# A change to a kernel

A Trainium2 kernel in raw Bass. Each change is traced through the code before it is run; then its result is given, and at the end why.

## The inputs

From the reference program:

~~~python
D_MODEL = 1024
BATCH = 1
SEQ = 256
DEPTH = 2
SSM_GROUP = 16
SSM_GROUPS = 32
SSM_WIDTH = SSM_GROUP * SSM_GROUPS
SSM_STATE = 64
N_HEADS = 8
HEAD_DIM = 64
V_DIM = 2 * HEAD_DIM
QK_WIDTH = N_HEADS * 2 * HEAD_DIM
ATTN_WIDTH = N_HEADS * V_DIM
Q_BLOCK = 128
ROPE_THETA = 10000.0
IN_COLS = SSM_WIDTH + 2 * QK_WIDTH + ATTN_WIDTH + 2 * D_MODEL
SPLITS = [SSM_WIDTH,
          SSM_WIDTH + QK_WIDTH,
          SSM_WIDTH + 2 * QK_WIDTH,
          SSM_WIDTH + 2 * QK_WIDTH + ATTN_WIDTH,
          SSM_WIDTH + 2 * QK_WIDTH + ATTN_WIDTH + D_MODEL]
D_FF = 2816
N_EXPERTS = 8
TOP_K = 2
N_DENSE = (DEPTH + 1) // 2
N_MOE = DEPTH // 2
EPS = 1e-6
SUBLN_EPS = 1e-5
kernel_name = 'hybrid_s5_diffattn_moe_trunk'
~~~

The reference program's inputs, by name, type and shape:

~~~text
x: float32 [1, 256, 1024]
positions: int32 [1, 256]
mix_norm: float32 [2, 1024]
w_in: float32 [2, 1024, 5632]
ssm_lambda_re: float32 [2, 32, 64]
ssm_lambda_im: float32 [2, 32, 64]
ssm_log_dt: float32 [2, 32]
ssm_b_re: float32 [2, 32, 64, 16]
ssm_b_im: float32 [2, 32, 64, 16]
ssm_c_re: float32 [2, 32, 16, 64]
ssm_c_im: float32 [2, 32, 16, 64]
ssm_d: float32 [2, 32, 16]
w_glu: float32 [2, 512, 512]
b_glu: float32 [2, 512]
lambda_q1: float32 [2, 64]
lambda_k1: float32 [2, 64]
lambda_q2: float32 [2, 64]
lambda_k2: float32 [2, 64]
subln: float32 [2, 128]
w_proj_ssm: float32 [2, 512, 1024]
w_proj_attn: float32 [2, 1024, 1024]
w_out: float32 [2, 1024, 1024]
ffn_norm: float32 [2, 1024]
dense_w_gate: float32 [1, 1024, 2816]
dense_w_up: float32 [1, 1024, 2816]
dense_w_down: float32 [1, 2816, 1024]
router_w: float32 [1, 1024, 8]
moe_w_gate: float32 [1, 8, 1024, 2816]
moe_w_up: float32 [1, 8, 1024, 2816]
moe_w_down: float32 [1, 8, 2816, 1024]
final_norm: float32 [1024]
~~~

## The kernel

This version passes the check below. Parts that the changes do not touch are left out, as marked.

~~~python
import math
from contextlib import ExitStack
import numpy as np
import concourse.bass as bass
from concourse import mybir
F32 = mybir.dt.float32
F32R = mybir.dt.float32r
BF16 = mybir.dt.bfloat16
I32 = mybir.dt.int32
U32 = mybir.dt.uint32
ALU = mybir.AluOpType
ACT = mybir.ActivationFunctionType
AX_X = mybir.AxisListType.X
P = 128
SEQ, D, DEPTH = 256, 1024, 2
NT = SEQ // P
KD = D // P
GROUPS, GCH, STATE = 32, 16, 64
PAIRS = GROUPS * STATE // P
SSM_W = GROUPS * GCH
CT = SSM_W // P
CHUNKS = PAIRS // 2
HEADS, HD = 8, 64
SCALE = HD ** -0.5
FF, EXPERTS = 2816, 8
FB = 256
NJ = FF // FB
EPS, SUB_EPS = 1e-6, 1e-5
DOUBLINGS = [1 << n for n in range(8)]
PROLOGUE = 0
NEG = -1.0e30
MAX_ROUNDS = EXPERTS + 3
TWO_PI_HI, TWO_PI_MID = 6.28125, 0.0019350051879882812
TWO_PI_LO = 2 * math.pi - TWO_PI_HI - TWO_PI_MID
ROUND = 12582912.0
PI_IN = 3.1415925
SLOT = 2048
SEG = 33
NRAW, NW, AHEAD = 4, 3, 2
RAW_POS = [i % 4 if i < 24 else (i - 24) % 3 for i in range(SEG)]
RAW_USES = [RAW_POS.count(p) for p in range(NRAW)]
GROUP_BLOCK = 512
BLOCK_COUNT = 18
U_BLOCK, GLU, PS0, PA0, WO0 = 0, 11, 12, 13, 16
PAIR_OF = [0, 1, 0, 1, 0, 1, 0, 0, 0, 0, 0, 0, 0, 1, 0, 1, 0, 1]
LATE_SLOTS = [(11, 0, 1), (13, 0, 2), (12, 0, 1), (13, 1, 2), (14, 0, 1), (15, 0, 2), (15, 1, 2),
              (16, 0, 2), (17, 0, 2), (16, 1, 2), (17, 1, 2)]
EVAC_BY_ACT = {0, 5, 6, 7, 8, 9, 10, 11}
ACCA_L = 2 * len(EVAC_BY_ACT)
ACCV_L = 2 * (BLOCK_COUNT - len(EVAC_BY_ACT))
def slot_block(i):
    if i < 22:
        return i // 2, i % 2, 2
    return LATE_SLOTS[i - 22]
GELU_FROM = {9: 0, 13: 1, 17: 2, 21: 3}
GELU_TO = {10: 0, 14: 1, 18: 2, 21: 3}
def block_column(b):
    return ((b - PS0) // 2 if b < WO0 else b - WO0) * 512
def lam_init(l):
    return 0.8 - 0.6 * math.exp(-0.3 * l)
FFN_SLOTS = [("g", 0), ("u", 0)]
# ... lines 62 to 64 left out
FFN_AT = {what: i for i, what in enumerate(FFN_SLOTS)}
ROUND_SLOTS = [("g", 0), ("u", 0), ("g", 1), ("u", 1)]
# ... lines 67 to 69 left out
ROUND_AT = {what: i for i, what in enumerate(ROUND_SLOTS)}
SCATTER_BANKS = [2, 3, 7, 2]
NR, RAHEAD = 5, 3
LOADED = NR + RAHEAD
ROUND_POS = [i % 5 if i < 25 else (i - 25) % 4 for i in range(SEG)]
ROUND_USES = [ROUND_POS.count(p) for p in range(NR)]
COLUMN_ARRAYS = [
# ... lines 77 to 84 left out
COL_AT = {n: sum(k for _, k, _ in COLUMN_ARRAYS[:i]) for i, (n, _, _) in enumerate(COLUMN_ARRAYS)}
COLUMNS = sum(k for _, k, _ in COLUMN_ARRAYS)
def before_in(pos, i):
    for back in range(i - 1, i - 1 - SEG, -1):
        if pos[back % SEG] == pos[i]:
            return back
def mixer_mid(s):
    todo = []
    if s in (6, 8, 10, 12):
        todo.append(("qkT", (s - 4) // 2))
    if 0 <= s - 15 < HEADS:
        todo.append(("scores", s - 15))
    if 0 <= s - 16 < HEADS:
        todo.append(("wT", s - 16))
    return todo
# ... lines 100 to 112 left out
TR = []
for _l in range(DEPTH):
# ... lines 115 to 119 left out
            if _w in ("qkT", "mT"):
                TR += [(_l, _w, 2 * _h), (_l, _w, 2 * _h + 1)]
    TR += [(_l, "h2", g) for g in range(4)]
    TR += [(_l, "act", j) for j in range(NJ)] if _l == 0 else [(1, "logitsT", 0), (1, "logits", 0), (1, "places", 0),
                                                                    (1, "hs", 0), (1, "hs", 1)]
TR_AT = {what: n for n, what in enumerate(TR)}
ROUND_TR = ["ST"] + [f"act{j}" for j in range(NJ - 1)] + ["hs0", f"act{NJ - 1}", "hs1"]
def trunk(nc, t):
    ctx = ExitStack()
    with ctx:
        here = [(nc.sbuf_base + 63) // 64 * 64]
        def at(name, shape, dt, addr):
            return nc.alloc_sbuf_tensor_at(name, list(shape), dt, offset=addr)
        def size(shape, dt):
            n = 2 if dt == BF16 else 4
            for s in shape[1:]:
                n *= s
            return (n + 31) // 32 * 32
        def sb(name, shape, dt=F32):
            a = here[0]
            here[0] += size(shape, dt)
            return at(name, shape, dt, a)
        def room(nbytes):
            a = here[0]
            here[0] += nbytes
            return a
        def sem(name):
            return ctx.enter_context(nc.semaphore(name))
        x = sb("x_tok", [P, NT, D])
        hTh = sb("hT_hi", [P, KD, SEQ], F32R)
        hTl = sb("hT_lo", [P, KD, SEQ], F32R)
# ... lines 151 to 160 left out
        def column(name, k, **split):
            inner = " ".join(split)
            return cols[:, COL_AT[name]:COL_AT[name] + k].rearrange(f"p ({inner} k) -> p {inner} k", **split)
# ... lines 164 to 190 left out
        a_q, a_k, a_v = room(8192), room(8192), room(8192)
        a_u, a_yh, a_yl = room(4096), room(4096), room(4096)
# ... lines 193 to 225 left out
        Bst = sb("s5_b", [P, 2, CT, P])
        Cre = sb("s5_c_re", [P, PAIRS, 32])
        Cin = sb("s5_c_nim", [P, PAIRS, 32])
        act_t = at("act_tok", [P, NT, FB], F32, a_q)
        sg = at("silu_g", [P, NT, FB], F32, a_q + 2048)
        aTh = at("actT_hi", [P, 2, SEQ], F32R, a_q + 4096)
        aTl = at("actT_lo", [P, 2, SEQ], F32R, a_q + 6144)
        hsh = at("hsT_hi", [P, KD, P], F32R, a_k)
        hsl = at("hsT_lo", [P, KD, P], F32R, a_k + 4096)
        bTh = at("eactT_hi", [P, 2, 2, P], F32R, a_yl)
# ... lines 236 to 240 left out
        S = at("select", [P, NT, P], F32, a_att)
        ST = at("selectT", [P, SEQ], F32, a_att + 1024)
# ... lines 243 to 245 left out
        def rt(name, shape, dt=F32):
            a = mp[0]
            mp[0] += size(shape, dt)
            return at(name, shape, dt, a)
# ... lines 250 to 265 left out
        M = rt("chosen", [P, NT, 8])
# ... lines 267 to 285 left out
        def su(name, shape, dt=F32):
            a = sp_[0]
            sp_[0] += size(shape, dt)
            return at(name, shape, dt, a)
# ... lines 290 to 309 left out
        PS = ctx.enter_context(nc.psum_tensor("psum", [P, 8, 512], F32))
        def bank(b):
            return PS[:, b, :]
        s_raw = [sem(f"raw_landed{p}") for p in range(NR)]
        s_hi, s_lo, s_used = sem("w_hi_ready"), sem("w_lo_ready"), sem("w_used")
# ... lines 315 to 321 left out
        s_tr, s_thi, s_trf = sem("tr_written"), sem("tr_hi_taken"), sem("tr_free")
# ... lines 323 to 328 left out
        s_sc, s_nb, s_ex, s_w = sem("scores_written"), sem("exp_bias_ready"), sem("exp_ready"), sem("attn_w_ready")
        s_osq, s_ors, s_on = sem("o_squared"), sem("o_rstd_ready"), sem("o_normed")
        s_m = sem("m_ready")
        s_gu, s_sg, s_act = sem("gate_up_written"), sem("silu_ready"), sem("act_ready")
        s_lg, s_route = sem("exp_second_ready"), sem("routed")
        s_M = sem("choices_ready")
        s_rwh, s_rwl = sem("router_w_hi_ready"), sem("router_w_lo_ready")
        s_S, s_ysb, s_scat, s_scatv = sem("select_ready"), sem("y_copied"), sem("scattered"), sem("scatter_taken")
        s_fin = sem("out_ready")
        R_TR = len(ROUND_TR)
        TR0 = len(TR)
        USED_MIX, USED_FFN = 15, 2 * NJ
        GU0 = NT * NJ
        def used(seg, i, r=None):
            if seg in (0, 2):
                blk, h, n = slot_block(i)
                if h == n - 1:
                    return s_acc, 2 * (BLOCK_COUNT * (seg // 2) + blk + 1)
                mine = sum(1 for k in range(i + 1) if slot_block(k)[1] != slot_block(k)[2] - 1)
                return s_used, (0 if seg == 0 else USED_MIX + USED_FFN) + mine
            slots = FFN_SLOTS if seg == 1 else ROUND_SLOTS
            kind, j = slots[i]
            if kind == "u":
                return s_gu, NT * (j + 1) if seg == 1 else r * NJ + (GU0 + j + 1)
            mine = sum(1 for k in range(i + 1) if slots[k][0] != "u")
            if seg == 1:
                return s_used, USED_MIX + mine
            return s_used, r * USED_FFN + (2 * USED_MIX + USED_FFN + mine)
        def nslot(seg, i, r=None):
            return seg * SEG + i if seg < 3 else r * SEG + (3 * SEG + i)
        def raw_of(seg, i):
            p = (RAW_POS if seg < 3 else ROUND_POS)[i]
            return raw[:, p, :] if p < NRAW else rawx[:, 0, :]
        def split_of(seg, i):
            p = i % NW if seg < 3 else ROUND_POS[i]
            if p < NW:
                return wh[:, p, :], wl[:, p, :]
            return whx[p - NW][:, 0, :], wlx[p - NW][:, 0, :]
        def landed(seg, i, r=None):
            if seg < 3:
                p = RAW_POS[i]
                return s_raw[p], 16 * (seg * RAW_USES[p] + RAW_POS[:i + 1].count(p))
            p = ROUND_POS[i]
            n = (3 * RAW_USES[p] if p < NRAW else 0) + ROUND_POS[:i + 1].count(p)
            return s_raw[p], r * (16 * ROUND_USES[p]) + 16 * n
        def act_split(act, seg, i, r=None, ahead=False):
# ... lines 375 to 386 left out
            elif seg == 3 or i < NW:
                if seg:
                    act.wait_ge(*used(seg - 1, i - NW + SEG))
            else:
                act.wait_ge(*used(seg, i - NW))
            nc.scalar.activation(split_of(seg, i)[0], raw_of(seg, i), ACT.Copy).then_inc(s_hi, 1)
        def dve_split(dve, seg, i, r=None, ahead=False):
            dve.wait_ge(s_hi, nslot(seg, i + (SEG + 1 if ahead else 1), r))
            h, l_ = split_of(seg, i)
            nc.vector.tensor_tensor(l_, raw_of(seg, i), h.bitcast(F32), ALU.subtract).then_inc(s_lo, 1)
        def split_ahead(split, eng, seg, i):
            if i + AHEAD < SEG:
                split(eng, seg, i + AHEAD)
            elif seg < 2:
                split(eng, seg + 1, i + AHEAD - SEG)
        def parts(seg, i, k):
            return [a.rearrange("p (k n) -> p k n", k=k) for a in split_of(seg, i)]
        def round_split(split, eng, i, r):
            n = i + RAHEAD
            split(eng, 3, n % SEG, r, ahead=n >= SEG)
        class Own:
            def __init__(self, eng, s):
                self.eng, self.s, self.n, self.r, self.per = eng, s, 0, None, 0
            def do(self, ins):
                ins.then_inc(self.s, 1)
                self.n += 1
            def settle(self):
                if self.r is None:
                    self.eng.wait_ge(self.s, self.n)
                else:
                    self.eng.wait_ge(self.s, self.r * self.per + self.n)
# ... lines 418 to 421 left out
            def load(seg, i, src, r=None, ahead=False):
                if seg < 3:
                    before = seg * SEG + before_in(RAW_POS, i)
                    if before >= 0:
                        sp.wait_ge(s_lo, before + 1)
                elif r is PROLOGUE:
                    sp.wait_ge(s_lo, 3 * SEG + before_in(RAW_POS, i) + 1)
                else:
                    sp.wait_ge(s_lo, nslot(3, before_in(ROUND_POS, i) + (SEG + 1 if ahead else 1), r))
                sp.dma_start(raw_of(seg, i), src).then_inc(landed(seg, i, 0)[0], 16)
            sp.dma_start(x[:, :, :], t["x"].rearrange("(t p) d -> p t d", p=P)).then_inc(s_x0, 16)
            def load_s5(l):
                sp.dma_start(Bst[:, :, :, :], t["s5_b"][l]).then_inc(s_b, 16)
                sp.dma_start(Craw[:, :, :, :], t["s5_c"][l]).then_inc(s_c, 16)
# ... lines 436 to 444 left out
            def round_src(i, e):
                return stream[bass.ds(e * SEG + (3 * SEG + i), 1), :, :].rearrange("o p n -> (o p) n")
# ... lines 447 to 452 left out
            def load_round(r, ahead):
                e = sp.value_load(eI[0:1, bass.ds(r, 1)], min_val=0, max_val=EXPERTS - 1)
                for i in range(LOADED, SEG):
                    load(3, i, round_src(i, e), r)
                e = sp.value_load(eI[0:1, bass.ds(r + 1, 1)], min_val=0, max_val=EXPERTS - 1)
                for i in range(ahead):
                    load(3, i, round_src(i, e), r, ahead=True)
# ... lines 460 to 467 left out
        def start_turns(e, own, l, p0, w):
            T = tab[:, p0:p0 + 8]
            own.do(e.memset(T[:, :, 0, 0:1], 1.0))
            own.do(e.memset(T[:, :, 1, 0:1], 0.0))
            own.do(e.tensor_copy(w[:, :, 0:1], s5c[:, l, p0:p0 + 8].rearrange("p (q o) -> p q o", o=1)))
            own.do(e.tensor_copy(w[:, :, 1:2], s5s[:, l, p0:p0 + 8].rearrange("p (q o) -> p q o", o=1)))
            own.settle()
        def double_turns(e, own, p0, w, tmp, n):
            T = tab[:, p0:p0 + 8]
# ... lines 477 to 497 left out
        def _(pool):
# ... lines 499 to 509 left out
            def rms_power(n, m, src, dst, k, scale, eps, got, tell):
                pool.wait_ge(got, n)
                own.do(nc.gpsimd.tensor_scalar(m[:, 0:k], src[:, 0:k], scale, eps, ALU.mult, ALU.add))
                own.settle()
                nc.gpsimd.tensor_tensor(dst[:, 0:k], m[:, 0:k], mhalf[:, 0:k], ALU.pow).then_inc(tell, 1)
            rms_power(1, mean, stat, rstd, NT, 1.0 / D, EPS, s_ss, s_rstd)
            for l in range(DEPTH):
# ... lines 517 to 525 left out
                for s in range(SEG):
                    if 4 <= s < 12:
                        q = s % 2
                        pool.wait_ge(s_accV, ACCV_L * l + s - 3)
                        A = ropeA if q == 0 else ropeC
# ... lines 531 to 559 left out
        def _(act):
# ... lines 561 to 564 left out
            def norm_sums(row_tile=None):
                for q in range(NT):
                    if row_tile:
                        row_tile(q)
                    i = nc.scalar.activation(outsq[:, q, :], x[:, q, :], ACT.Square, accum_out=stat[:, q:q + 1])
                    if q == NT - 1:
                        i.then_inc(s_ss, 1)
# ... lines 572 to 579 left out
            NA = NT * 32
# ... lines 581 to 586 left out
            def norm_hi(l, which):
                for g in range(4):
                    n = TR_AT[l, ("h1", "h2")[which], g]
                    act.wait_ge(s_tr, n + 1)
                    for kk in range(2):
                        k = 2 * g + kk
                        i = nc.scalar.activation(hTh[:, k, :], bank(4 + n % 2)[:, kk * 256:(kk + 1) * 256], ACT.Copy,
                                                 scale=gains[:, which, l, k:k + 1])
                        if kk:
                            i.then_inc(s_thi, 1)
            for l in range(DEPTH):
# ... lines 598 to 600 left out
                for s in range(SEG):
# ... lines 602 to 652 left out
                    if s in (6, 8, 10, 12):
                        b = (s - 4) // 2
                        dst = qT if b < 3 else kT
                        for q in range(NT):
# ... lines 657 to 659 left out
                            nc.scalar.activation(dst[:, h0:h0 + 4, q * P:(q + 1) * P],
                                                 bank(4 + n % 2).rearrange("p (h n) -> p h n", h=4), ACT.Copy).then_inc(s_trf, 1)
                    if 0 <= s - 15 < HEADS:
                        h = s - 15
                        act.wait_ge(s_nb, HEADS * l + h + 1)
                        if h:
                            act.wait_ge(s_tr, TR_AT[l, "wT", h - 1] + 1)
                        for q in range(NT):
                            n, off = (q + 1) * P, q * P
# ... lines 669 to 677 left out
                    if s in (28, 30):
                        for g in (s - 28, s - 27):
                            n = TR_AT[l, "mT", g]
                            act.wait_ge(s_tr, n + 1)
                            nc.scalar.activation(hTh[:, 2 * g:2 * g + 2, :],
                                                 bank(4 + n % 2).rearrange("p (k n) -> p k n", k=2), ACT.Copy,
# ... lines 684 to 689 left out
                if l == 0:
                    for j in range(NJ):
                        if j < NJ - 1:
                            split_ahead(act_split, act, 1, FFN_AT["g", j + 1] - AHEAD)
                            split_ahead(act_split, act, 1, FFN_AT["u", j + 1] - AHEAD)
                        for q in range(NT):
                            act.wait_ge(s_gu, NT * j + q + 1)
                            nc.scalar.activation(sg[:, q, :], bank(6 + q)[:, 0:FB], ACT.Silu).then_inc(s_sg, 1)
                        split_ahead(act_split, act, 1, FFN_AT["d", j] - AHEAD)
                        n = TR_AT[0, "act", j]
                        act.wait_ge(s_tr, n + 1)
                        nc.scalar.activation(aTh[:, :, :], bank(4 + n % 2).rearrange("p (k n) -> p k n", k=2),
                                             ACT.Copy).then_inc(s_thi, 1)
                    for i in range(SEG - AHEAD, SEG):
                        split_ahead(act_split, act, 1, i)
# ... lines 705 to 710 left out
            def hs_hi(b, g):
                for kk in range(4):
                    k = 4 * g + kk
                    i = nc.scalar.activation(hsh[:, k, :], b[:, kk * P:(kk + 1) * P], ACT.Copy,
                                             scale=gains[:, 1, 1, k:k + 1])
                i.then_inc(s_thi, 1)
            act.wait_ge(s_lg, 1)
            nc.scalar.activation(den[:, :], ex2[:, :], ACT.Exp).then_inc(s_lg, 1)
            for g in range(2):
                n = TR_AT[1, "hs", g]
                act.wait_ge(s_tr, n + 1)
                hs_hi(bank(4 + n % 2), g)
            act.wait_ge(s_route, 1)
            rounds = act.value_load(rI[0:1, 0:1], min_val=EXPERTS, max_val=MAX_ROUNDS)
            with act.Fori(0, rounds) as r:
                def written(name):
                    n = TR0 + ROUND_TR.index(name)
                    act.wait_ge(s_tr, r * R_TR + (n + 1))
                    return bank(4 + n % 2)
                def act_hi(j):
                    b = written(f"act{j}")
                    nc.scalar.activation(bTh[:, j % 2], b[:, 0:256].rearrange("p (k n) -> p k n", k=2),
                                         ACT.Copy).then_inc(s_thi, 1)
                for i in range(SEG):
# ... lines 735 to 741 left out
                    if kind == "u":
                        if j:
                            act_hi(j - 1) if j < NJ - 1 else None
                        act.wait_ge(s_gu, r * NJ + (GU0 + j + 1))
                        if j:
                            act.wait_ge(s_act, r * NJ + (GU0 + j))
                        nc.scalar.activation(sg[:, 0, :], bank(6 + j % 2)[:, 0:FB], ACT.Silu).then_inc(s_sg, 1)
                        if j == NJ - 1:
                            act_hi(j - 1)
                            hs_hi(written("hs0"), 0)
                            round_split(act_split, act, i, r)
                act.wait_ge(s_used, r * USED_FFN + (2 * USED_MIX + 2 * USED_FFN))
                for c in range(2):
                    nc.scalar.activation(ysb[:, c * 512:(c + 1) * 512], bank(c), ACT.Copy).then_inc(s_ysb, 1)
# ... lines 756 to 758 left out
        def _(dve):
            own = Own(dve, s_dve)
            V = nc.vector
            def norm(n):
                dve.wait_ge(s_rstd, n)
                for q in range(NT):
                    i = V.tensor_scalar(xn[:, q, :], x[:, q, :], rstd[:, q:q + 1], None, ALU.mult)
                i.then_inc(s_xn, 1)
# ... lines 767 to 774 left out
            NA = NT * 32
# ... lines 776 to 832 left out
            def scale_c(l):
                dve.wait_ge(s_c, 16 * (l + 1))
                fr = s5fr[:, l, :].rearrange("p (q o) -> p q o", o=1).to_broadcast([P, PAIRS, GCH])
                fi = s5fi[:, l, :].rearrange("p (q o) -> p q o", o=1).to_broadcast([P, PAIRS, GCH])
                own.do(V.tensor_tensor(Ctmp[:, 0], Craw[:, 0], fr, ALU.mult))
                own.do(V.tensor_tensor(Ctmp[:, 1], Craw[:, 1], fi, ALU.mult))
                own.settle()
                for g in range(2):
                    a, b = slice(g * 64, g * 64 + 64), slice(g * 16, g * 16 + 16)
                    own.do(V.tensor_tensor(Cre[a, :, b], Ctmp[a, 0], Ctmp[a, 1], ALU.subtract))
                own.settle()
                own.do(V.tensor_tensor(Ctmp[:, 0], Craw[:, 0], fi, ALU.mult))
                own.do(V.tensor_tensor(Ctmp[:, 1], Craw[:, 1], fr, ALU.mult))
                own.settle()
                own.do(V.tensor_scalar(Ctmp[:, 0], Ctmp[:, 0], -1.0, None, ALU.mult))
                own.settle()
                for g in range(2):
                    a, b = slice(g * 64, g * 64 + 64), slice(g * 16, g * 16 + 16)
                    i = V.tensor_tensor(Cin[a, :, b], Ctmp[a, 0], Ctmp[a, 1], ALU.subtract)
                    if g:
                        i.then_inc(s_prep, 1)
            thi = [0]
            def lo_of(dst, src, hi, scale, last=True):
                i = V.scalar_tensor_tensor(dst, src, scale, hi.bitcast(F32), ALU.mult, ALU.subtract)
                if last:
                    i.then_inc(s_trf, 1)
            def norm_lo(l, which):
                for g in range(4):
                    n = TR_AT[l, ("h1", "h2")[which], g]
                    thi[0] += 1
                    dve.wait_ge(s_thi, thi[0])
                    for kk in range(2):
                        k = 2 * g + kk
                        lo_of(hTl[:, k, :], bank(4 + n % 2)[:, kk * 256:(kk + 1) * 256], hTh[:, k, :],
                              gains[:, which, l, k:k + 1], last=bool(kk))
            def rope(l, b, q):
# ... lines 869 to 875 left out
                A = ropeA if q == 0 else ropeC
# ... lines 877 to 887 left out
            def out_block(l, b):
                pair, cs = PAIR_OF[b], slice(block_column(b), block_column(b) + 512)
                for q in range(NT):
                    dve.wait_ge(s_acc, 2 * (BLOCK_COUNT * l + b) + q + 1)
                    src = bank(2 * pair + q)
                    if b < WO0:
                        g_ = gs if b in (PS0, PS0 + 2) else ga
                        i = V.scalar_tensor_tensor(g_[:, q, cs], g_[:, q, cs], 1.0, src, ALU.add, ALU.mult)
                    else:
                        i = V.tensor_tensor(x[:, q, cs], x[:, q, cs], src, ALU.add)
                    i.then_inc(s_accV, 1)
                    accv[0] += 1
            def turns(ns):
                for n in ns:
                    double_turns(V, own, 0, wpow, tabt, n)
# ... lines 903 to 907 left out
            for l in range(DEPTH):
# ... lines 909 to 911 left out
                for s in range(SEG):
# ... lines 913 to 986 left out
                    if 0 <= s - 3 < PAIRS:
# ... lines 988 to 994 left out
                        R_, I_ = rr[:, b, p % 2, :], ri[:, b, p % 2, :]
# ... lines 996 to 1017 left out
                    if s == 23:
# ... lines 1019 to 1022 left out
                        V.scalar_tensor_tensor(ySl[:, :, :].rearrange("p c n -> p (c n)"), uT[:, :, :].rearrange("p c n -> p (c n)"), 0.25,
                                               ySh[:, :, :].rearrange("p c n -> p (c n)").bitcast(F32), ALU.mult,
                                               ALU.subtract).then_inc(s_ygl, 1)
                    if l or s >= 3:
                        split_ahead(dve_split, dve, seg, s)
# ... lines 1028 to 1045 left out
                if l == 0:
                    for j in range(NJ):
                        if j < NJ - 1:
                            split_ahead(dve_split, dve, 1, FFN_AT["g", j + 1] - AHEAD)
                            split_ahead(dve_split, dve, 1, FFN_AT["u", j + 1] - AHEAD)
                        for q in range(NT):
                            dve.wait_ge(s_sg, NT * j + q + 1)
                            V.tensor_tensor(act_t[:, q, :], sg[:, q, :], bank(6 + q)[:, FB:2 * FB],
                                            ALU.mult).then_inc(s_act, 1)
                        split_ahead(dve_split, dve, 1, FFN_AT["d", j] - AHEAD)
                        if j == 1:
                            scale_c(1)
                            start_turns(V, own, 1, 0, wpow)
                        if 2 <= j < 10:
                            turns(DOUBLINGS[j - 2:j - 1])
                        n = TR_AT[0, "act", j]
                        thi[0] += 1
                        dve.wait_ge(s_thi, thi[0])
                        V.tensor_tensor(aTl[:, :, :].rearrange("p k n -> p (k n)"), bank(4 + n % 2),
                                        aTh[:, :, :].rearrange("p k n -> p (k n)").bitcast(F32),
                                        ALU.subtract).then_inc(s_trf, 1)
                    for i in range(SEG - AHEAD, SEG):
                        split_ahead(dve_split, dve, 1, i)
                    dve.wait_ge(s_used, USED_MIX + USED_FFN)
                    for q in range(NT):
                        for c in range(2):
# ... lines 1072 to 1076 left out
            dve.wait_ge(s_rwh, 1)
            V.tensor_tensor(rwl[:, :, :], rw[:, :, :], rwh[:, :, :].bitcast(F32), ALU.subtract).then_inc(s_rwl, 1)
            dve_split(dve, 3, 0, PROLOGUE)
            def select():
                own.settle()
                for q in range(NT):
                    i = V.tensor_scalar(S[:, q, :], iota128[:, :], pcol[:, q:q + 1], None, ALU.is_equal)
                    if q:
                        i.then_inc(s_S, 1)
                    else:
                        own.do(i)
            n = TR_AT[1, "logitsT", 0]
            dve.wait_ge(s_tr, n + 1)
            V.tensor_copy(lgT[0:EXPERTS, :], bank(4 + n % 2)[0:EXPERTS, 0:SEQ]).then_inc(s_trf, 1)
            n = TR_AT[1, "logits", 0]
            dve.wait_ge(s_tr, n + 1)
            V.tensor_copy(lg[:, :, :], bank(4 + n % 2)[:, 0:16].rearrange("p (t e) -> p t e", t=NT)).then_inc(s_trf, 1)
            dve.wait_ge(s_trf, n + 1)
            for q in range(NT):
                own.do(V.max(top[:, q, :], lg[:, q, :]))
# ... lines 1097 to 1100 left out
            own.do(V.tensor_copy(topf[:, :, :], topi[:, :, :]))
            V.tensor_tensor(ex2[:, :], top[:, :, 1], top[:, :, 0], ALU.subtract).then_inc(s_lg, 1)
            own.settle()
            dve.wait_ge(s_const, 2)
# ... lines 1105 to 1166 left out
            def hs_lo(b, g):
                for kk in range(4):
                    k = 4 * g + kk
                    lo_of(hsl[:, k, :], b[:, kk * P:(kk + 1) * P], hsh[:, k, :],
                          gains[:, 1, 1, k:k + 1], last=(kk == 3))
# ... lines 1172 to 1180 left out
            with dve.Fori(0, rounds) as r:
                own.r = r
                his = [0]
                def hi_taken(name):
                    his[0] += 1
                    dve.wait_ge(s_thi, r * (2 + NJ) + (THI0 + his[0]))
                    return bank(4 + (TR0 + ROUND_TR.index(name)) % 2)
                def act_lo(j):
                    b = hi_taken(f"act{j}")
                    V.tensor_tensor(bTl[:, j % 2].rearrange("p k n -> p (k n)"), b[:, 0:256],
                                    bTh[:, j % 2].rearrange("p k n -> p (k n)").bitcast(F32),
                                    ALU.subtract).then_inc(s_trf, 1)
                own.do(V.tensor_copy(gcol[:, :], gateR[:, :, bass.ds(r, 1)].rearrange("p t o -> p (t o)")))
                for i in range(SEG):
# ... lines 1195 to 1201 left out
                    if i == 0:
                        n = TR0 + ROUND_TR.index("ST")
                        dve.wait_ge(s_tr, r * R_TR + (n + 1))
                        V.tensor_copy(ST[:, :], bank(4 + n % 2)[:, 0:256]).then_inc(s_trf, 1)
                    if i == SEG // 2:
                        own.do(V.tensor_copy(pcol[:, :], placeR[:, :, bass.ds(r + 1, 1)].rearrange("p t o -> p (t o)")))
                        select()
                    if kind == "u":
                        if j and j < NJ - 1:
                            act_lo(j - 1)
                        dve.wait_ge(s_sg, r * NJ + (GU0 + j + 1))
                        if j == NJ - 1:
                            dve.wait_ge(s_tr, r * R_TR + (TR0 + ROUND_TR.index(f"act{j - 1}") + 1))
                        V.tensor_tensor(act_t[:, 0, :], sg[:, 0, :], bank(6 + j % 2)[:, FB:2 * FB], ALU.mult).then_inc(s_act, 1)
                        if j == NJ - 1:
                            act_lo(j - 1)
                            hs_lo(hi_taken("hs0"), 0)
# ... lines 1219 to 1233 left out
        def _(pe):
            mm = nc.tensor.matmul
            def mm3(out, lh, ll, rh, rl, start, stop):
                mm(out, lh, rh, start=start, stop=False)
                mm(out, ll, rh, start=False, stop=False)
                return mm(out, lh, rl, start=False, stop=stop)
            def tr_bank(n):
                if n >= 2:
                    pe.wait_ge(s_trf, n - 1)
                return bank(4 + n % 2)
            def tr_bank_r(r, name):
                n = TR0 + ROUND_TR.index(name)
                pe.wait_ge(s_trf, r * R_TR + (n - 1))
                return bank(4 + n % 2)
            def transposes(dst, srcs):
                for k, s in enumerate(srcs):
                    i = nc.tensor.transpose(dst[:, k * P:(k + 1) * P], s, ident[:, :])
                i.then_inc(s_tr, 1)
            def to_T(l, name, src):
                for g in range(4):
                    transposes(tr_bank(TR_AT[l, name, g]),
                               [src[:, q, k * P:(k + 1) * P] for k in (2 * g, 2 * g + 1) for q in range(NT)])
# ... lines 1256 to 1323 left out
            def acc_free(l, b, q=1):
                if b in EVAC_BY_ACT:
                    pe.wait_ge(s_accA, ACCA_L * l + 2 * sum(1 for k in range(b) if k in EVAC_BY_ACT) + q + 1)
                else:
                    pe.wait_ge(s_accV, ACCV_L * l + 2 * sum(1 for k in range(b) if k not in EVAC_BY_ACT) + q + 1)
            pe.wait_ge(s_const, 1)
            for l in range(DEPTH):
# ... lines 1331 to 1333 left out
                for s in range(SEG):
# ... lines 1335 to 1353 left out
                    H, L = parts(seg, s, 4)
                    if blk in (U_BLOCK, GLU):
                        ah, al = (hTh, hTl) if blk == U_BLOCK else (ySh, ySl)
                        for c in range(CT):
# ... lines 1358 to 1369 left out
                            elif h < nh - 1 and c == CT - 1:
                                i.then_inc(s_used, 1)
                    else:
                        ah, al = ((ySh, ySl) if blk in (PS0, PS0 + 2) else (yBh, yBl) if blk in (PA0, PA0 + 2)
                                  else (hTh, hTl))
                        for q in range(NT):
# ... lines 1376 to 1387 left out
                            elif q == NT - 1:
                                i.then_inc(s_used, 1)
                    between(l, mixer_tail(s))
                pe.wait_ge(s_xn, 2 + 3 * l)
                to_T(l, "h2", xn)
                if l:
                    pe.wait_ge(s_trf, TR_AT[l, "h2", 3] + 1)
                if l == 0:
                    def turn2(j):
                        b = tr_bank(TR_AT[0, "act", j])
                        pe.wait_ge(s_act, NT * (j + 1))
                        transposes(b, [act_t[:, q, k * P:(k + 1) * P] for k in range(2) for q in range(NT)])
                    def gate_up2(j):
                        ig, iu = FFN_AT["g", j], FFN_AT["u", j]
                        for q in range(NT):
                            if q and j:
                                turn2(j - 1)
                            tk = slice(q * P, (q + 1) * P)
                            if j:
                                pe.wait_ge(s_act, NT * (j - 1) + q + 1)
                            for n, i_ in enumerate((ig, iu)):
                                if q == 0:
                                    pe.wait_ge(s_lo, nslot(1, i_) + 1)
                                H, L = parts(1, i_, KD)
                                for k in range(KD):
                                    if (j, q, n, k % 2) == (0, 0, 0, 0):
                                        pe.wait_ge(s_trf, TR_AT[0, "h2", k // 2] + 1)
                                    i = mm3(bank(6 + q)[:, n * FB:(n + 1) * FB], hTh[:, k, tk], hTl[:, k, tk],
                                            H[:, k, :], L[:, k, :], start=(k == 0 and n == 0), stop=(k == KD - 1 and n == 1))
                                if n == 0 and q == NT - 1:
                                    i.then_inc(s_used, 1)
                            i.then_inc(s_gu, 1)
                    gate_up2(0)
                    for j in range(NJ):
                        if j < NJ - 1:
                            gate_up2(j + 1)
                        if j == NJ - 1:
                            turn2(j)
                        i_ = FFN_AT["d", j]
                        pe.wait_ge(s_trf, TR_AT[0, "act", j] + 1)
                        pe.wait_ge(s_lo, nslot(1, i_) + 1)
                        H, L = parts(1, i_, 2)
                        for q in range(NT):
                            for c in range(2):
                                for k in range(2):
                                    i = mm3(bank(2 * q + c), aTh[:, k, q * P:(q + 1) * P], aTl[:, k, q * P:(q + 1) * P],
                                            H[:, k, c * 512:(c + 1) * 512], L[:, k, c * 512:(c + 1) * 512],
                                            start=(j == 0 and k == 0), stop=(j == NJ - 1 and k == 1))
                        i.then_inc(s_used, 1)
            pe.wait_ge(s_rwl, 1)
            b = tr_bank(TR_AT[1, "logitsT", 0])
            for k in range(KD):
                i = mm3(b[0:EXPERTS, 0:SEQ], rwh[:, k, :], rwl[:, k, :], hTh[:, k, :], hTl[:, k, :],
                        start=(k == 0), stop=(k == KD - 1))
            i.then_inc(s_tr, 1)
            b = tr_bank(TR_AT[1, "logits", 0])
            pe.wait_ge(s_trf, TR_AT[1, "logitsT", 0] + 1)
            for q in range(NT):
                i = nc.tensor.transpose(b[:, q * 8:(q + 1) * 8], lgT[0:EXPERTS, q * P:(q + 1) * P],
                                        ident[0:EXPERTS, 0:EXPERTS])
            i.then_inc(s_tr, 1)
            b = tr_bank(TR_AT[1, "places", 0])
            pe.wait_ge(s_M, 1)
# ... lines 1451 to 1453 left out
            mm(b[:, 16:24], ones[:, :], M[:, 0, :], start=False, stop=False)
            mm(b[:, 16:24], ones[:, :], M[:, 1, :], start=False, stop=True).then_inc(s_tr, 1)
            def gather(b, g):
                for kk in range(4):
                    k = 4 * g + kk
                    for q in range(NT):
                        i = mm(b[:, kk * P:(kk + 1) * P], xn[:, q, k * P:(k + 1) * P], S[:, q, :],
                               start=(kk == 0 and q == 0), stop=(kk == 3 and q == 1))
                i.then_inc(s_tr, 1)
            pe.wait_ge(s_S, 1)
            for g in range(2):
                gather(tr_bank(TR_AT[1, "hs", g]), g)
            pe.wait_ge(s_trf, TR_AT[1, "hs", 1] + 1)
            pe.wait_ge(s_route, 1)
            rounds = pe.value_load(rI[0:1, 0:1], min_val=EXPERTS, max_val=MAX_ROUNDS)
            with pe.Fori(0, rounds) as r:
                transposes(tr_bank_r(r, "ST"), [S[:, q, :] for q in range(NT)])
                pe.wait_ge(s_trf, r * R_TR + TR0)
                def up(i):
                    kind, j = ROUND_SLOTS[i]
                    n = "gu".index(kind)
                    if n == 0 and j >= 2:
                        pe.wait_ge(s_act, r * NJ + (GU0 + j - 1))
                    if n == 0 and j == 1:
                        pe.wait_ge(s_scatv, r * 4 + 3)
                    pe.wait_ge(s_lo, nslot(3, i, r) + 1)
                    H, L = parts(3, i, KD)
                    for k in range(KD):
                        m = mm3(bank(6 + j % 2)[:, n * FB:(n + 1) * FB], hsh[:, k, :], hsl[:, k, :],
                                H[:, k, :], L[:, k, :], start=(k == 0 and n == 0), stop=(k == KD - 1 and n == 1))
                    m.then_inc(s_gu if n else s_used, 1)
                def turn(j):
                    b = tr_bank_r(r, f"act{j}")
                    pe.wait_ge(s_act, r * NJ + (GU0 + j + 1))
                    transposes(b, [act_t[:, 0, k * P:(k + 1) * P] for k in range(2)])
                def down(i):
                    j = ROUND_SLOTS[i][1]
                    pe.wait_ge(s_lo, nslot(3, i, r) + 1)
                    pe.wait_ge(s_trf, r * R_TR + (TR0 + ROUND_TR.index(f"act{j}") + 1))
                    H, L = parts(3, i, 2)
                    for c in range(2):
                        for k in range(2):
                            m = mm3(bank(c), bTh[:, j % 2, k, :], bTl[:, j % 2, k, :], H[:, k, c * 512:(c + 1) * 512],
                                    L[:, k, c * 512:(c + 1) * 512], start=(j == 0 and k == 0),
                                    stop=(j == NJ - 1 and k == 1))
                    m.then_inc(s_used, 1)
                for i in range(SEG):
                    kind, j = ROUND_SLOTS[i]
# ... lines 1502 to 1521 left out
def by_chunk(a, n):
    return a.reshape(DEPTH, n, P).transpose(2, 0, 1)
def inv_freq():
    return (10000.0 ** (-np.arange(0, HD, 2, dtype=np.float32) / HD)).astype(np.float32).reshape(1, -1)
def wide_b(b):
    w = np.zeros((DEPTH, P, CT, P), b.dtype)
    v = b.transpose(0, 1, 3, 2).reshape(DEPTH, CT, P // GCH, GCH, STATE)
    for g in range(P // GCH):
        w[:, g * GCH:(g + 1) * GCH, :, (g % 2) * STATE:(g % 2 + 1) * STATE] = v[:, :, g].transpose(0, 2, 1, 3)
    return w
def slot_of(w, k0, k, c0, n):
    return w[k0 * P:(k0 + k) * P, c0:c0 + n].reshape(k, P, n).transpose(1, 0, 2).reshape(P, SLOT)
def mixer_slot(a, l, i):
    blk, h, _ = slot_block(i)
    if blk < GLU:
        return slot_of(a["w_in"][l], 4 * h, 4, blk * 512, 512)
    if blk == GLU:
        return slot_of(a["w_glu"][l], 0, 4, 0, 512)
    name = "w_proj_ssm" if blk in (PS0, PS0 + 2) else "w_proj_attn" if blk < WO0 else "w_out"
    return slot_of(a[name][l], 4 * h, 4, block_column(blk), 512)
def ffn_slot(gate, up, down, what):
    kind, j = what
    if kind == "d":
        return slot_of(down, 2 * j, 2, 0, D)
    return slot_of(gate if kind == "g" else up, 0, KD, j * FB, FB)
def weight_stream(a):
    dense = a["dense_w_gate"][0], a["dense_w_up"][0], a["dense_w_down"][0]
    slots = [mixer_slot(a, 0, i) for i in range(SEG)]
    slots += [ffn_slot(*dense, what) for what in FFN_SLOTS]
    slots += [mixer_slot(a, 1, i) for i in range(SEG)]
    for e in range(EXPERTS):
        one = a["moe_w_gate"][0, e], a["moe_w_up"][0, e], a["moe_w_down"][0, e]
        slots += [ffn_slot(*one, what) for what in ROUND_SLOTS]
    return np.stack(slots)
INPUTS = {
# ... lines 1557 to 1568 left out
def kernel(**inputs):
# ... lines 1570 to 1574 left out
    for name, lay in INPUTS.items():
        a = np.ascontiguousarray(lay(given))
        arrays[f"in_{name}"] = a
        t[name] = nc.dram_tensor(f"in_{name}", a.shape, mybir.dt.from_np(a.dtype), kind="ExternalInput").ap()
    t["out"] = nc.dram_tensor("out_trunk", (SEQ, D), F32, kind="ExternalOutput").ap()
# ... lines 1580 to 1583 left out
~~~

## The check

Each version is built for the chip and then run in the instruction-level simulator with its race detector on. The run must end, and the outputs must be finite and agree with the reference within bounds. A version can fail by a data race, a semaphore race, a deadlock, NaN or inf, wrong values, a read of memory that it has not written, or a refusal by the build. The simulator fills memory that was never written with NaN and refuses most reads of bytes that still belong to an earlier tile.

## Change 1, to the kernel above

~~~diff
--- before.py
+++ after.py
@@ -120,7 +120,7 @@
             if _w in ("qkT", "mT"):
                 TR += [(_l, _w, 2 * _h), (_l, _w, 2 * _h + 1)]
     TR += [(_l, "h2", g) for g in range(4)]
-    TR += [(_l, "act", j) for j in range(NJ)] if _l == 0 else [(1, "logitsT", 0), (1, "logits", 0), (1, "places", 0),
+    TR += [] if _l == 0 else [(1, "logitsT", 0), (1, "logits", 0), (1, "places", 0),
                                                                     (1, "hs", 0), (1, "hs", 1)]
 TR_AT = {what: n for n, what in enumerate(TR)}
 ROUND_TR = ["ST"] + [f"act{j}" for j in range(NJ - 1)] + ["hs0", f"act{NJ - 1}", "hs1"]
@@ -226,8 +226,8 @@
         Bst = sb("s5_b", [P, 2, CT, P])
         Cre = sb("s5_c_re", [P, PAIRS, 32])
         Cin = sb("s5_c_nim", [P, PAIRS, 32])
-        act_t = at("act_tok", [P, NT, FB], F32, a_q)
-        sg = at("silu_g", [P, NT, FB], F32, a_q + 2048)
+        act_t = at("act_ff", [P, 2 * SEQ], F32, a_q)
+        sg = at("silu_g", [P, 2 * SEQ], F32, a_q + 2048)
         aTh = at("actT_hi", [P, 2, SEQ], F32R, a_q + 4096)
         aTl = at("actT_lo", [P, 2, SEQ], F32R, a_q + 6144)
         hsh = at("hsT_hi", [P, KD, P], F32R, a_k)
@@ -329,6 +329,7 @@
         s_sc, s_nb, s_ex, s_w = sem("scores_written"), sem("exp_bias_ready"), sem("exp_ready"), sem("attn_w_ready")
         s_osq, s_ors, s_on = sem("o_squared"), sem("o_rstd_ready"), sem("o_normed")
         s_m = sem("m_ready")
+        s_alo = sem("actT_lo_ready")
         s_gu, s_sg, s_act = sem("gate_up_written"), sem("silu_ready"), sem("act_ready")
         s_lg, s_route = sem("exp_second_ready"), sem("routed")
         s_M = sem("choices_ready")
@@ -338,7 +339,7 @@
         R_TR = len(ROUND_TR)
         TR0 = len(TR)
         USED_MIX, USED_FFN = 15, 2 * NJ
-        GU0 = NT * NJ
+        GU0 = NJ
         def used(seg, i, r=None):
             if seg in (0, 2):
                 blk, h, n = slot_block(i)
@@ -349,13 +350,15 @@
             slots = FFN_SLOTS if seg == 1 else ROUND_SLOTS
             kind, j = slots[i]
             if kind == "u":
-                return s_gu, NT * (j + 1) if seg == 1 else r * NJ + (GU0 + j + 1)
+                return s_gu, j + 1 if seg == 1 else r * NJ + (GU0 + j + 1)
             mine = sum(1 for k in range(i + 1) if slots[k][0] != "u")
             if seg == 1:
                 return s_used, USED_MIX + mine
             return s_used, r * USED_FFN + (2 * USED_MIX + USED_FFN + mine)
         def nslot(seg, i, r=None):
             return seg * SEG + i if seg < 3 else r * SEG + (3 * SEG + i)
+        def gate_bank(j):
+            return 6 - 2 * (j % 2)
         def raw_of(seg, i):
             p = (RAW_POS if seg < 3 else ROUND_POS)[i]
             return raw[:, p, :] if p < NRAW else rawx[:, 0, :]
@@ -692,13 +695,13 @@
                         if j < NJ - 1:
                             split_ahead(act_split, act, 1, FFN_AT["g", j + 1] - AHEAD)
                             split_ahead(act_split, act, 1, FFN_AT["u", j + 1] - AHEAD)
-                        for q in range(NT):
-                            act.wait_ge(s_gu, NT * j + q + 1)
-                            nc.scalar.activation(sg[:, q, :], bank(6 + q)[:, 0:FB], ACT.Silu).then_inc(s_sg, 1)
+                        act.wait_ge(*used(1, FFN_AT["g", j]))
+                        if j:
+                            act.wait_ge(s_act, j)
+                        nc.scalar.activation(sg[:, :], bank(gate_bank(j)), ACT.Silu).then_inc(s_sg, 1)
                         split_ahead(act_split, act, 1, FFN_AT["d", j] - AHEAD)
-                        n = TR_AT[0, "act", j]
-                        act.wait_ge(s_tr, n + 1)
-                        nc.scalar.activation(aTh[:, :, :], bank(4 + n % 2).rearrange("p (k n) -> p k n", k=2),
+                        act.wait_ge(s_act, j + 1)
+                        nc.scalar.activation(aTh[:, :, :], act_t[:, :].rearrange("p (k n) -> p k n", k=2),
                                              ACT.Copy).then_inc(s_thi, 1)
                     for i in range(SEG - AHEAD, SEG):
                         split_ahead(act_split, act, 1, i)
@@ -745,7 +748,7 @@
                         act.wait_ge(s_gu, r * NJ + (GU0 + j + 1))
                         if j:
                             act.wait_ge(s_act, r * NJ + (GU0 + j))
-                        nc.scalar.activation(sg[:, 0, :], bank(6 + j % 2)[:, 0:FB], ACT.Silu).then_inc(s_sg, 1)
+                        nc.scalar.activation(sg[:, 0:FB], bank(6 + j % 2)[:, 0:FB], ACT.Silu).then_inc(s_sg, 1)
                         if j == NJ - 1:
                             act_hi(j - 1)
                             hs_hi(written("hs0"), 0)
@@ -1048,22 +1051,22 @@
                         if j < NJ - 1:
                             split_ahead(dve_split, dve, 1, FFN_AT["g", j + 1] - AHEAD)
                             split_ahead(dve_split, dve, 1, FFN_AT["u", j + 1] - AHEAD)
-                        for q in range(NT):
-                            dve.wait_ge(s_sg, NT * j + q + 1)
-                            V.tensor_tensor(act_t[:, q, :], sg[:, q, :], bank(6 + q)[:, FB:2 * FB],
-                                            ALU.mult).then_inc(s_act, 1)
+                        dve.wait_ge(s_sg, j + 1)
+                        dve.wait_ge(s_gu, j + 1)
+                        if j:
+                            dve.wait_ge(s_alo, j)
+                        V.tensor_tensor(act_t[:, :], sg[:, :], bank(gate_bank(j) + 1), ALU.mult).then_inc(s_act, 1)
                         split_ahead(dve_split, dve, 1, FFN_AT["d", j] - AHEAD)
                         if j == 1:
                             scale_c(1)
                             start_turns(V, own, 1, 0, wpow)
                         if 2 <= j < 10:
                             turns(DOUBLINGS[j - 2:j - 1])
-                        n = TR_AT[0, "act", j]
                         thi[0] += 1
                         dve.wait_ge(s_thi, thi[0])
-                        V.tensor_tensor(aTl[:, :, :].rearrange("p k n -> p (k n)"), bank(4 + n % 2),
+                        V.tensor_tensor(aTl[:, :, :].rearrange("p k n -> p (k n)"), act_t[:, :],
                                         aTh[:, :, :].rearrange("p k n -> p (k n)").bitcast(F32),
-                                        ALU.subtract).then_inc(s_trf, 1)
+                                        ALU.subtract).then_inc(s_alo, 1)
                     for i in range(SEG - AHEAD, SEG):
                         split_ahead(dve_split, dve, 1, i)
                     dve.wait_ge(s_used, USED_MIX + USED_FFN)
@@ -1212,7 +1215,7 @@
                         dve.wait_ge(s_sg, r * NJ + (GU0 + j + 1))
                         if j == NJ - 1:
                             dve.wait_ge(s_tr, r * R_TR + (TR0 + ROUND_TR.index(f"act{j - 1}") + 1))
-                        V.tensor_tensor(act_t[:, 0, :], sg[:, 0, :], bank(6 + j % 2)[:, FB:2 * FB], ALU.mult).then_inc(s_act, 1)
+                        V.tensor_tensor(act_t[:, 0:FB], sg[:, 0:FB], bank(6 + j % 2)[:, FB:2 * FB], ALU.mult).then_inc(s_act, 1)
                         if j == NJ - 1:
                             act_lo(j - 1)
                             hs_lo(hi_taken("hs0"), 0)
@@ -1393,38 +1396,28 @@
                 if l:
                     pe.wait_ge(s_trf, TR_AT[l, "h2", 3] + 1)
                 if l == 0:
-                    def turn2(j):
-                        b = tr_bank(TR_AT[0, "act", j])
-                        pe.wait_ge(s_act, NT * (j + 1))
-                        transposes(b, [act_t[:, q, k * P:(k + 1) * P] for k in range(2) for q in range(NT)])
                     def gate_up2(j):
-                        ig, iu = FFN_AT["g", j], FFN_AT["u", j]
-                        for q in range(NT):
-                            if q and j:
-                                turn2(j - 1)
-                            tk = slice(q * P, (q + 1) * P)
-                            if j:
-                                pe.wait_ge(s_act, NT * (j - 1) + q + 1)
-                            for n, i_ in enumerate((ig, iu)):
-                                if q == 0:
-                                    pe.wait_ge(s_lo, nslot(1, i_) + 1)
-                                H, L = parts(1, i_, KD)
+                        for n, what in enumerate("gu"):
+                            i_ = FFN_AT[what, j]
+                            if j >= 2:
+                                pe.wait_ge(s_act, j - 1)
+                            pe.wait_ge(s_lo, nslot(1, i_) + 1)
+                            H, L = parts(1, i_, KD)
+                            for c in range(2):
+                                cs = slice(c * P, (c + 1) * P)
                                 for k in range(KD):
-                                    if (j, q, n, k % 2) == (0, 0, 0, 0):
+                                    if (j, n, c, k % 2) == (0, 0, 0, 0):
                                         pe.wait_ge(s_trf, TR_AT[0, "h2", k // 2] + 1)
-                                    i = mm3(bank(6 + q)[:, n * FB:(n + 1) * FB], hTh[:, k, tk], hTl[:, k, tk],
-                                            H[:, k, :], L[:, k, :], start=(k == 0 and n == 0), stop=(k == KD - 1 and n == 1))
-                                if n == 0 and q == NT - 1:
-                                    i.then_inc(s_used, 1)
-                            i.then_inc(s_gu, 1)
+                                    i = mm3(bank(gate_bank(j) + n)[:, c * SEQ:(c + 1) * SEQ], H[:, k, cs], L[:, k, cs],
+                                            hTh[:, k, :], hTl[:, k, :], start=(k == 0 and c == 0),
+                                            stop=(k == KD - 1 and c == 1))
+                            i.then_inc(s_gu if n else s_used, 1)
                     gate_up2(0)
                     for j in range(NJ):
                         if j < NJ - 1:
                             gate_up2(j + 1)
-                        if j == NJ - 1:
-                            turn2(j)
                         i_ = FFN_AT["d", j]
-                        pe.wait_ge(s_trf, TR_AT[0, "act", j] + 1)
+                        pe.wait_ge(s_alo, j + 1)
                         pe.wait_ge(s_lo, nslot(1, i_) + 1)
                         H, L = parts(1, i_, 2)
                         for q in range(NT):
@@ -1485,7 +1478,7 @@
                 def turn(j):
                     b = tr_bank_r(r, f"act{j}")
                     pe.wait_ge(s_act, r * NJ + (GU0 + j + 1))
-                    transposes(b, [act_t[:, 0, k * P:(k + 1) * P] for k in range(2)])
+                    transposes(b, [act_t[:, k * P:(k + 1) * P] for k in range(2)])
                 def down(i):
                     j = ROUND_SLOTS[i][1]
                     pe.wait_ge(s_lo, nslot(3, i, r) + 1)
~~~

### Trace

1. The hunks in order.
 - TR loses its 11 ("act", j) entries for layer 0, so TR0 and later indices drop by 11.
 - `act_t` and `sg` become [P, 512] at a_q and a_q+2048.
 - New semaphore `s_alo`.
 - GU0 goes from 22 to 11; `used` for "u" in segment 1 gives `s_gu, j + 1`.
 - `gate_bank(j)`: 6 for even j, 4 for odd j.
 - ACT dense loop: one Silu of 512 columns; `aTh` is copied from `act_t`.
 - ACT round: `sg[:, 0:FB]`.
 - DVE dense loop: one multiply; `aTl` comes from `act_t` and increments `s_alo`.
 - DVE round: 2-D slices.
 - PE: `turn2` is gone, and gate/up runs with weights stationary into banks 6/7 or 4/5.
 - PE round `turn`: 2-D slices.

2. TR and its counters. The removed `turn2` gave 11 `s_tr` increments and the removed DVE subtract gave 11 `s_trf`. Both now vanish together with 11 TR entries. `s_thi` still gets one ACT increment per j and `thi[0]` one per j. The odd drop swaps banks 4 and 5 for later transposes, but the printed users compute `4 + n % 2` from the same n. The counts agree.

3. Shapes and bytes. [P, 512] in F32 is 2048 bytes per partition, as [P, 2, 256] was, so `act_t` ends where `sg` starts and `sg` ends at a_q+4096, where `aTh` starts. The round slices 0:256 and k*P of `act_t` address the old q=0 half. No space changes.

4. Arithmetic. `H[:, k, cs]` is [128, 128] stationary and `hTh[:, k, :]` is [128, 256] moving. The output is features by tokens, in columns c*256 to c*256+255. For c=0, k=0 `start` clears the bits of the whole 2 KiB bank; c=1 then overwrites on clear bits, since every matmul covers all four quadrants (the Trainium skill, "PSUM — Partial Sum Buffer"). So `act_t` column c*256+t holds feature j*256+c*128+p. The down slot has rows (2j+k)*128+p, and `aTh[:, k, q*P:(q+1)*P]` is stationary with k=c. The product is the right one.

5. Operand legality. The multiply reads `sg` from SBUF and one PSUM bank. The `aTl` subtract reads two SBUF tensors that both start at partition 0. Silu reads one full bank of 512 fp32. All are within the engines' rules.

6. PSUM reuse. Does gate_up2(1) hit banks 4 and 5 while h2 groups are still being read? gate_up2(0) waits at k=0,2,4,6 for `s_trf` up to `TR_AT[0, "h2", 3] + 1`. DVE signals each group after its last read, and it started only after ACT's `s_thi`. For j=2, banks 6 and 7 wait on `s_act` >= 1, multiply 0 done, which itself followed Silu 0 through `s_sg`. For j=10 the wait is `s_act` >= 9, multiply 8, the last reader of those banks. Silu reads bank 6 or 4 while PE writes bank 7 or 5, which are different banks. This holds.

7. `sg` and `act_t` reuse. Silu j waits `s_act` >= j, so multiply j-1 has read `sg`. Multiply j waits `s_alo` >= j, so subtract j-1 has read `act_t`; that subtract waited on `s_thi`, hence after ACT's copy j-1 read `act_t`. Both buffers are covered.

8. Semaphore values and weight reuse. PE increments `s_used` after g_j and after d_j, and `s_gu` once after u_j: 22 and 11 in all, matching USED_FFN = 22 and GU0 = 11. `s_act` and `s_sg` also reach 11. For deadlock, take j=1: ACT splits g2 and u2 after g1 and u1 are used. PE's gate_up2(1) needs only splits made in trip 0, while down(0) needs `s_alo` >= 1 from trip 0. No cycle shows in the printed lines.

9. `aTh`/`aTl` reuse. These are single buffers. PE reads them in down(j-1), and ACT rewrites `aTh` for j after `act.wait_ge(s_act, j + 1)`. Before the change ACT waited for `turn2(j)`, which PE issued after down(j-1): inside gate_up2(j+1) for j <= 9, and through `if j == NJ - 1: turn2(j)` for j=10. What replaces that order? PE now runs gu(0), gu(1), down(0), gu(2), down(1), ..., gu(10), down(9), down(10). The chain to `s_act` j+1 goes through `s_gu` j+1, which is gu(j), and gu(j) comes before down(j-1) on PE. That chain alone does not order the write after the read.

10. Another order might come from the weight split just before the copy: `split_ahead(act_split, act, 1, FFN_AT["d", j] - AHEAD)` splits slot d_j and waits `used(seg, i - NW)` with NW = 3. FFN_SLOTS is partly left out, but 33 slots, the first pair g0,u0 and the split order fix it as g0,u0,g1,u1,d0,g2,u2,d1,... So d_j sits at 4+3j for j <= 9. For j=1, slot 7 waits for slot 4, d0, so down(0) is complete before `aTh` is rewritten. For j=5, slot 19 waits for slot 16, d4. For j=9, slot 31 waits for slot 28, d8. Trips 1 to 9 are therefore ordered, incidentally, by the weight buffer.

11. Last trip, j=10. There is no g11 or u11, so d10 is slot 32 directly after d9 at 31. Slot 32 waits for slot 29, which is g10: `s_used` = 15 + mine at g10, reached before gu(10) ends. The `if j < NJ - 1` splits are skipped. The remaining printed ACT waits are `s_used` for g10, `s_act` >= 10, then `s_act` >= 11. Multiply 10 waits `s_sg` >= 11, `s_gu` >= 11 and `s_alo` >= 10. None of these needs down(9), whose `s_used` increment comes after g10's.

12. So once gu(10) finishes, PE starts down(9): 2 q by 2 c by 2 k by 3 = 24 matmuls of 512 columns reading `aTh` and `aTl`. Meanwhile DVE multiplies 512 columns and ACT writes the same `aTh` for j=10. Besides the split's `s_hi`, DVE then waits only for `s_thi` before rewriting `aTl`. Engines are ordered only by semaphores (the Trainium skill, "Trainium Architecture — The Big Picture"). Part of act_split is left out, but its printed branch for seg 1, i=32 waits only on slot 29.

13. Elsewhere: after the loop, DVE's `s_used` wait for USED_MIX + USED_FFN covers down(10). Layer 1 reuse of banks 4 and 5 comes after these reads in ACT's and DVE's streams; its opening PE lines are left out.

14. Weighing. Shapes, product, banks and counters hold. The one fault is the ACT write of `aTh`, and the DVE write of `aTl`, in trip 10 against PE's down(9) reads, which nothing orders. It is present on every schedule and likely overlaps in time too. Wrong values could follow from it, but the race detector should report it first. The forecast is a data race.

Verdict before the run: it fails with a data race (chance of passing: 5 in 100).

### Result

The version failed with a data race.

~~~text
RaceCondition: Single-core race (core 0)
WRITE(actT_hi_117) without proper synchronization with prior op READ(actT_hi_117) which is PE instruction #2417, but this WRITE is only synchronized with PE instructions through #2408.
Prior Instruction I-7644 :  PE Matmult out=[dt.float32@psum_set+512:[[4096, 128], [1, 512]]] in=[dt.float32r@w_lo_54_set+2560:[[6144, 128], [1, 512]], dt.float32r@actT_hi_117_set:[[512, 128], [1, 128]]] start_tensor_calc=False stop_tensor_calc=False tile_size=(128, 128) tile_position=(0, 0) 
Current Instruction I-2146 : ACT Activation wait:S[act_ready]>=11 out=[dt.float32r@actT_hi_117_set:[[512, 128], [1, 512]]] in=[dt.float32@act_ff_115_set:[[512, 128], [1, 512]], 0, 1, 0] func=ActivationFunctionType.Copy  update:S[tr_hi_taken]++1
~~~

## Trying a fix

Step 12 found it. The READ, PE #2417, is down(9) at q=0, c=1, k=0: `w_lo` offset 2560 is slot 31's buffer, 2048, plus 512. The WRITE, I-2146, is trip 10's `aTh` copy, and #2408 fits gate_up2(10)'s last matmul.

~~~diff
--- before.py
+++ after.py
@@ -702,4 +702,6 @@
                         split_ahead(act_split, act, 1, FFN_AT["d", j] - AHEAD)
                         act.wait_ge(s_act, j + 1)
+                        if j:
+                            act.wait_ge(*used(1, FFN_AT["d", j - 1]))
                         nc.scalar.activation(aTh[:, :, :], act_t[:, :].rearrange("p (k n) -> p k n", k=2),
                                              ACT.Copy).then_inc(s_thi, 1)
~~~

In trip 10 the wait is `s_used` >= 15 + 21 = 36, raised by down(9)'s last matmul, so every read of `aTh` and `aTl` precedes the copy. DVE's `aTl` write follows through `s_thi`. No deadlock: down(j-1) needs splits and `s_alo` from trip j-1 and g, u splits made before it. The later `s_used` increments are all PE's, in order. The remaining risk is a hidden fault in left-out lines that use `GU0` or transpose bank parity. Chance of passing: 86 in 100.

The patched version passed the check.

The run confirms that the added wait removes the race: trip 10's copy of `aTh` now follows down(9), and `aTl` follows through `s_thi`. This cures the fault and gives up the overlap of that copy, and of what waits behind it, with down(9); in trips 1 to 9 the weight split already waits for the same count. Slot 31 and the count 36 rest on the partly left-out `FFN_SLOTS`. The patched version was not run on a chip.

## Why change 1 failed

Only semaphores order the engines ("Trainium Architecture — The Big Picture" in the Trainium skill), so the rewrite of a single buffer needs a wait that reaches its last reader. Before the change, `act.wait_ge(s_tr, n + 1)` gave it: `turn2(j)` raised that count, and PE issued it after down(j-1). A chip could feed j=10 activations into down(9), giving wrong sums; this was not run.

The trace in hindsight. The forecast was right. Steps 9 to 12 decided it: the lost `turn2` wait, then the accidental cover by the weight slots, then its absence in trip 10. Recounted, d9 is slot 31, d10 slot 32, g10 slot 29, and down(9) has 24 matmuls.

One phrase of step 2 is false: the DVE subtract is not removed, since it stays, reads `act_t` and increments `s_alo` in place of `s_trf`. The count of 11 lost `s_trf` increments stands.

Step 10 reconstructed the partly left-out `FFN_SLOTS`; the weight buffer in the message agrees with d9 at slot 31. Step 12 leaned on the printed branch of act_split, and the message confirms that nothing unseen covered trip 10.

The second race named, DVE's `aTl` write, is not in the message; in the patched version it is ordered through `s_thi`, because ACT's copy now waits for down(9). Step 13's open point on layer 1's bank reuse raised no report in the patched version.

To carry over. When a change removes a step whose semaphore gated the rewrite of a single-buffered operand, check that the waits that remain, directly or through other engines, order the rewrite after the last read of the old contents. Try the last trip separately, because the weight-slot wait that covered the other trips can fall on a different slot there.
